# A change to a kernel

A Trainium2 kernel in Tile for eight cores. Each change is traced through the code before it is run; then its result is given, and at the end why.

## The inputs

From the reference program:

~~~python
D_MODEL = 1024
BATCH = 1
SEQ = 256
DEPTH = 1
GRID_W = 64
CTX_LEN = 256
HEAD_DIM = 64
RWKV_WIDTH = D_MODEL
RWKV_HEADS = RWKV_WIDTH // HEAD_DIM
DECAY_LORA = 64
ICLR_LORA = 64
GATE_LORA = 128
GN_EPS = 64e-5
NORM_EPS = 1e-12
CONV_WIDTH = D_MODEL
CONV_GROUPS = CONV_WIDTH // HEAD_DIM
CONV_K = 3
N_EXPERTS = 32
TOP_K = 4
D_FF = D_MODEL
SWIGLU_LIMIT = 7.0
SWIGLU_ALPHA = 1.702
MOE_BLOCK = 256
RMS_EPS = 1e-6
K_OFF = 0
V_OFF = K_OFF + RWKV_WIDTH
DECAY_OFF = V_OFF + RWKV_WIDTH
ICLR_OFF = DECAY_OFF + 2 * DECAY_LORA
STATE_COLS = ICLR_OFF + 2 * ICLR_LORA
R_OFF = STATE_COLS
GLORA_OFF = R_OFF + RWKV_WIDTH
SHIFT_COLS = GLORA_OFF + GATE_LORA
CONV_OFF = SHIFT_COLS
GATE_OFF = CONV_OFF + 3 * CONV_WIDTH
N_IN = GATE_OFF + 2 * D_MODEL
kernel_name = 'hybrid_rwkv7_shortconv_moe_diffusion_block'
~~~

The reference program's inputs, by name, type and shape, before any split over the cores:

~~~text
x: bfloat16 [1, 256, 1024]
c: bfloat16 [1, 1024]
ctx: bfloat16 [1, 256, 1024]
c_ctx: bfloat16 [1024]
w_ada: bfloat16 [1, 1024, 6144]
b_ada: bfloat16 [1, 6144]
norm_pre_mix: bfloat16 [1, 1024]
norm_post_mix: bfloat16 [1, 1024]
norm_pre_ffn: bfloat16 [1, 1024]
norm_post_ffn: bfloat16 [1, 1024]
w_in: bfloat16 [1, 1024, 8576]
mu_shift: bfloat16 [1, 3456]
w0: bfloat16 [1, 2, 1024]
w_decay_up: bfloat16 [1, 2, 64, 1024]
a0: bfloat16 [1, 2, 1024]
w_iclr_up: bfloat16 [1, 2, 64, 1024]
k_k: bfloat16 [1, 1024]
k_a: bfloat16 [1, 1024]
r_k: bfloat16 [1, 16, 64]
w_gate_up: bfloat16 [1, 128, 1024]
ln_x_w: bfloat16 [1, 1024]
ln_x_b: bfloat16 [1, 1024]
conv_w: bfloat16 [1, 3, 1024]
w_out: bfloat16 [1, 1024, 1024]
w_router: bfloat16 [1, 1024, 32]
b_router: bfloat16 [1, 32]
w_exp_in: bfloat16 [1, 32, 1024, 2048]
b_exp_in: bfloat16 [1, 32, 2048]
w_exp_out: bfloat16 [1, 32, 1024, 1024]
b_exp_out: bfloat16 [1, 32, 1024]
~~~

## The kernel

This version passes the check below. Parts that the changes do not touch are left out, as marked.

~~~python
import contextlib
import math
import numpy as np
import concourse.bass as bass
import concourse.tile as tile
from concourse import mybir
BF = mybir.dt.bfloat16
F16 = mybir.dt.float16
F32 = mybir.dt.float32
OP = mybir.AluOpType
AF = mybir.ActivationFunctionType
GROUPS = [list(range(8))]
CEXP = 0.5 * math.exp(-0.5)
LN16 = math.log(16.0)
LN32 = math.log(32.0)
NSLOT = 128
NPRE = 10
NPRE2 = 8
def input_shard_spec():
    a = ("core_a", "core_b", "hbm")
    return {
        "w_ada": (None, None, a), "b_ada": (None, a),
        "w_decay_up": (None, None, None, a), "w_iclr_up": (None, None, None, a),
        "w0": (None, None, a), "a0": (None, None, a),
        "k_k": (None, a), "k_a": (None, a), "r_k": (None, a, None),
        "w_gate_up": (None, None, a), "ln_x_w": (None, a), "ln_x_b": (None, a),
        "conv_w": (None, None, a), "w_out": (None, a, None),
        "w_exp_in": (None, a, None, None), "b_exp_in": (None, a, None),
        "w_exp_out": (None, a, None, None), "b_exp_out": (None, a, None),
    }
def _const_table():
    p = np.arange(128)[:, None]
    f = np.arange(128)[None, :]
    same = (p // 32) == (f // 32)
    st16 = np.zeros((128, 128))
# ... lines 36 to 47 left out
def _sel_table():
    t = np.zeros((128, 8), np.float32)
    p = np.arange(128)
    for j in range(4):
        t[:, j] = p % 4 == j
    t[:, 4] = p % 2 == 0
    t[:, 5] = p % 2 == 1
    t[:, 6] = p < 64
    t[:, 7] = p >= 64
    return t
def kernel(tc, ins, outs):
    nc = tc.nc
    V, S, G, T, SY = nc.vector, nc.scalar, nc.gpsimd, nc.tensor, nc.sync
# ... lines 61 to 65 left out
    def cost(eng, o, fast=False):
        if not hasattr(o, "shape"):
            o = o.ap
        n = 1
        for v in o.shape[1:]:
            n *= v
        load[eng] += 0.04 + n * 0.00086 if eng == "S" else 0.06 + n * (0.0006 if fast else 0.00105)
    def tt(eng, o, a, b, op):
        if eng is V:
            cost("V", o, True)
        return eng.tensor_tensor(out=o, in0=a, in1=b, op=op)
    def ts(eng, o, a, s1, op0, s2=None, op1=None):
        if eng is V:
            cost("V", o, True)
        if op1 is None:
            return eng.tensor_scalar(out=o, in0=a, scalar1=s1, scalar2=None, op0=op0)
        return eng.tensor_scalar(out=o, in0=a, scalar1=s1, scalar2=s2, op0=op0, op1=op1)
    def stt(o, a, s, b, op0, op1):
        cost("V", o)
        return V.scalar_tensor_tensor(out=o, in0=a, scalar=s, in1=b, op0=op0, op1=op1)
    def act(o, i, f, **k):
        cost("S", o)
        return S.activation(o, i, f, **k)
    def mm(o, l, r, start=True, stop=True, **k):
        return T.matmul(o, l, r, start=start, stop=stop, **k)
    def evac(o, i, scale=None, eng=None):
        n = 1
        for v in o.shape[1:]:
            n *= v
        if eng == "S" or eng is None and load["S"] + n * 0.00086 <= load["V"] + n * 0.00105:
            cost("S", o)
            return S.activation(o, i, AF.Copy) if scale is None else act(o, i, AF.Copy, scale=scale)
        cost("V", o)
        return V.tensor_copy(o, i) if scale is None else V.tensor_scalar(out=o, in0=i, scalar1=scale, scalar2=None, op0=OP.mult)
    def after(a, b):
        tc.add_manual_dep(a.ins, b.ins.name, mybir.DependencyInfo(mybir.DependencyClass.NoSync, mybir.DependencyReason.DATA), reason="issue order")
    def rebalance():
        load["V"] = load["S"] = 0.0
    w1 = ins["w_exp_in"][0]
    w2 = ins["w_exp_out"][0]
    with tc.tile_pool(name="glob", bufs=1) as gp, tc.tile_pool(name="wexp", bufs=NPRE) as wp, contextlib.ExitStack() as octx:
        cst = gp.tile([128, 20, 128], F16, name="cst")
        ident = cst[:, C_ID, :]
        x2T = gp.tile([128, 8, 32], F32, name="x2T")
        g2n = gp.tile([128, 8], F32, name="g2n")
        h2all = gp.tile([128, 2, 1024], F16, name="h2all")
        gall = gp.tile([128, 2, 4], F32, name="gall")
        wchunks = {}
        def wsrc(e, part):
            if part < 4:
                fo = 1024 * (part % 2) + 512 * (part // 2)
                return w1[e, :, fo:fo + 512] if isinstance(e, int) else w1[e, :, fo:fo + 512].rearrange("o k f -> (o k) f")
            fo = 512 * (part - 4)
            return w2[e, :, fo:fo + 512] if isinstance(e, int) else w2[e, :, fo:fo + 512].rearrange("o k f -> (o k) f")
        def load_chunk(e, part, wp_=None):
            t = (wp_ or wp).tile([128, 8, 512], BF, name="wc", tag="wc")
            SY.dma_start(t[:], wsrc(e, part).rearrange("(k p) f -> p k f", p=128))
            wchunks[e, part] = t
        with contextlib.ExitStack() as mctx:
            mp = mctx.enter_context(tc.tile_pool(name="mix", bufs=1))
            pp = mctx.enter_context(tc.tile_pool(name="psm", bufs=8, space=bass.MemoryType.PSUM))
            mgc = tc.tile_pool(name="mixg", bufs=1, side="right")
            mgp = mgc.__enter__()
            mwc = tc.tile_pool(name="mixw", bufs=1)
            mw_ = mwc.__enter__()
            mac = tc.tile_pool(name="mixa", bufs=1)
            ma = mac.__enter__()
            def bank(dt=F32):
                return pp.tile([128, 512 if dt == F32 else 1024], dt, name="bk", tag="bk")
            prm = mp.tile([128, 128], BF, name="prm")
            rows = {}
            nrow = [0]
            def prow(key, ap, n, eng):
                rows[key] = nrow[0]
                eng.dma_start(prm[nrow[0]:nrow[0] + n, :], ap)
                nrow[0] += n
            r8 = lambda a: a.rearrange("(k p) -> k p", p=128)
            mu = ins["mu_shift"][0]
            blocks = [("k", 0, 1), ("v", 1024, 1), ("lwa", 2048, 0), ("r", 2304, 1),
                      ("lg", 3328, 0), ("gc", 4480, 1), ("xin", 5504, 1), ("ga", 6528, 1), ("gbr", 7552, 1), ("gb", 3456, 1)]
            wada = ma.tile([128, 8, 768], BF, name="wada", tag="big")
            xt = ma.tile([128, 4, 1024], BF, name="xt")
            xo = mp.tile([32, 1024], BF, name="xo")
            sel = mp.tile([128, 8], F32, name="sel")
            def load_ada(q):
                SY.dma_start(wada[:, 4 * q:4 * q + 4, :],
                             ins["w_ada"][0, 512 * q:512 * q + 512, :].rearrange("(k p) f -> p k f", p=128))
# ... lines 153 to 158 left out
            CC = nrow[0]
# ... lines 160 to 173 left out
            CA = nrow[0]
            wz = {}
            wv = ins["w_in"][0].rearrange("(k p) f -> p k f", p=128)
            wdu = ma.tile([128, 128], BF, name="wdu")
            wiu = ma.tile([128, 128], BF, name="wiu")
            wgu = ma.tile([128, 128], BF, name="wgu")
            def load_z(nm):
                _, off, sh = [b for b in blocks if b[0] == nm][0]
                w = 256 if nm == "lwa" else 128
                t = wz[nm] if nm in wz else (mgp if nm in ("gc", "xin", "ga", "gbr", "gb") else ma).tile([128, 8, w], BF, name="wz_" + nm)
                SY.dma_start(t[:], wv[:, :, bass.ds(off + pid * 128, 128)] if sh else wv[:, :, off:off + w])
                wz[nm] = t
            load_z("k")
            idb = mp.tile([128, 128], BF, name="idb")
            V.tensor_copy(idb[:], ident)
            pc = mp.tile([128, 128], F32, name="pc")
            def col(key, k=0, n=1):
                return pc[:, rows[key] + k:rows[key] + k + n]
            def pcols(a, b):
                pt = bank(BF)
                T.transpose(pt[:, :b], prm[:b, :], idb[:b, :b])
                V.tensor_copy(pc[:, a:b], pt[:, a:b])
            pcols(0, CC)
            sil = ma.tile([128, 8, 2], F16, name="sil")
            tnh = ma.tile([128, 16], F32, name="tnh")
            act(tnh[:], pc[:, :16], AF.Tanh, scale=0.5)
            for s_ in range(2):
                stt(sil[:, :, s_], tnh[:, 8 * s_:8 * s_ + 8], 1.0, pc[:, 8 * s_:8 * s_ + 8], OP.add, OP.mult)
            psm = bank()
            for i in range(6):
                for k in range(8):
                    mm(psm[:, 2 * i:2 * i + 2], wada[:, k, 128 * i:128 * i + 128], sil[:, k, :], k == 0, k == 7)
            modm = ma.tile([128, 6, 2], F32, name="modm")
            ts(V, modm[:], psm[:, :12].rearrange("p (i s) -> p i s", s=2), 0.5, OP.mult)
            tt(V, modm[:], modm[:], col("bada", 0, 6).unsqueeze(2).to_broadcast([128, 6, 2]), OP.add)
            moda = gp.tile([128, 8, 12], F32, name="moda")
# ... lines 210 to 213 left out
            gate_t = ma.tile([128, 8, 256], BF, name="wz_lwa")
# ... lines 215 to 221 left out
            SY.dma_start(cst[:, 1:, :], ctab[:, 1:, :])
            for nm in ("lg", "gc", "xin", "ga", "gbr", "gb"):
                load_z(nm)
            prow("r_k", ins["r_k"][0].flatten().unsqueeze(0), 1, G)
# ... lines 226 to 232 left out
            NR = nrow[0]
            for c in range(2):
                SY.dma_start(xo[16 * c:16 * c + 16, :], ins["x"][0, bass.ds(pid * 16 + 128 * c, 16), :])
            wo = mp.tile([128, 1024], BF, name="wo")
            SY.dma_start(wo[:], ins["w_out"][0])
            wr = mp.tile([128, 8, 32], BF, name="wr")
            G.dma_start(wr[:], ins["w_router"][0].rearrange("(k p) e -> p k e", p=128))
            br = mp.tile([1, 32], BF, name="br")
# ... lines 241 to 244 left out
            gs = mp.tile([128, 8, 2], F32, name="gs")
            for s_ in range(2):
                gs_inst = stt(gs[:, :, s_], mall[:, 8:16, s_], 1.0, col("npm", 0, 8), OP.add, OP.mult)
            nhalf = mp.tile([128, 8], F32, name="nhalf")
            V.memset(nhalf[:], -0.5)
            ss = mp.tile([128, 4], F32, name="ss")
            junk = ma.tile([128, 1024], F16, name="junk")
            rst = mp.tile([128, 4], F32, name="rst")
            dg = ma.tile([128, 4, 128], F16, name="dg")
            bx = ma.tile([128, 2, 6], F32, name="bx")
            ba = ma.tile([128, 2], F32, name="ba")
# ... lines 256 to 270 left out
            hTx = mgp.tile([128, 8, 256], F16, name="hTx")
            hTc = ma.tile([128, 8, 256], F16, name="hTc")
# ... lines 273 to 278 left out
            def zblock(nm, n, w0=0):
                ps = bank()
                sk = dict(skip_group_check=True)
                for k in range(8):
                    if n == 512:
                        mm(ps[:, :256], wz[nm][:, k, w0:w0 + 128], hTc[:, k, :], k == 0, False, **sk)
                    mm(ps[:, n - 256:n], wz[nm][:, k, w0:w0 + 128], hTx[:, k, :], k == 0 and n == 256, k == 7, **sk)
                return ps
            Dm = {}
            def shift_mats(nm, eng):
                n = 256 if nm in ("r", "lg") else 512
                D = ma.tile([128, 7, 128], F16, name="D_" + nm)
                msc = ma.tile([128, 7], F32, name="msc_" + nm)
                m_ = ts(eng, msc[:, 0:6], sel[:, 0:6], col("mu_" + nm), OP.mult)
                after(m_, gs_inst if eng is V else last_pow)
                if eng is V:
                    after(m_, last_dg)
# ... lines 296 to 303 left out
            def zraw(nm, n, w0=0, key=None):
                ps = zblock(nm, n, w0)
                z16 = ma.tile([128, 512], F16, name="z16", tag="z16", bufs=3)
                evac(z16[:, :n], ps[:, :n])
                return z16, n, key or nm
            def shift(zz):
                z16, n, nm = zz
                D = Dm[nm]
# ... lines 312 to 325 left out
            hw0 = mp.tile([128, 4], F32, name="hw0")
            ts(V, hw0[:, 0:2], col("w0", 0, 2), 0.5, OP.mult)
            ts(V, hw0[:, 2:4], col("a0", 0, 2), 0.5, OP.mult)
            cka = mp.tile([128, 1], F32, name="cka")
            ts(V, cka[:], col("k_a"), -1.0, OP.mult, 2.0, OP.add)
            bls = mp.tile([128, 2], F32, name="bls")
            V.memset(bls[:, 0:1], -LN16)
            V.memset(bls[:, 1:2], -LN32)
            b16 = mp.tile([128, 1], F32, name="b16")
            V.memset(b16[:], LN16)
            smask = ma.tile([128, 512], F32, name="smask")
# ... lines 337 to 339 left out
            for d in range(2):
                dl = ma.tile([128, 16], F32, name=f"dl{d}")
# ... lines 342 to 344 left out
            k16 = mw_.tile([128, 512], F16, name="k16")
            v16 = mw_.tile([128, 512], F16, name="v16")
            r16 = mw_.tile([128, 256], F16, name="r16")
            la16 = ma.tile([128, 512], F16, name="la16")
            tl16 = ma.tile([128, 512], F16, name="tl16")
            sg16 = ma.tile([128, 256], F16, name="sg16")
            sel2 = sel[:, 6:8]
            scr = ma.tile([128, 6, 512], F32, name="scr", tag="big")
            ep = mp.tile([128, 2, 16], F32, name="ep")
            At, Bt, Kt, Rt, kd2, ex, tas = [], [], [], [], [], [], []
            dcs = {}
            def decay_a(d):
# ... lines 357 to 361 left out
                C = scr[:, 2 + d, :]
# ... lines 363 to 365 left out
                mc = ma.tile([128, 16], F32, name=f"mc{d}")
                lc = ma.tile([128, 16], F32, name=f"lc{d}")
# ... lines 368 to 374 left out
                if d == 0:
                    tt(G, dl[:, 0:15], mc[:, 1:16], lc[:, 0:15], OP.add)
                else:
                    tt(G, dl[:, 1:8], lc[:, 0:7], mc[:, 1:8], OP.add)
                    tt(G, dl[:, 9:16], lc[:, 8:15], mc[:, 9:16], OP.add)
                    tt(G, dl[:, 0:1], lc[:, 15:16], mc[:, 0:1], OP.add)
                dcs[d] = C, Dx
            def decay_b(d):
                C, Dx = dcs[d]
                eA = ma.tile([128, 512], F16, name=f"eA{d}")
                eB = ma.tile([128, 512], F16, name=f"eB{d}")
                eR = ma.tile([128, 256], F16, name=f"eR{d}")
                if d == 0:
                    act(eB[:], C, AF.Exp, scale=-1.0, bias=bls[:, 1:2])
                    act(eA[:], Dx, AF.Exp)
                    act(eR[:], C[:, 256:], AF.Exp, bias=bls[:, 0:1])
                else:
                    act(eB[:], Dx, AF.Exp, bias=bls[:, 1:2])
                    act(eA[:], C, AF.Exp, scale=-1.0)
# ... lines 394 to 396 left out
            def iclr(d):
                pa = bank()
                mm(pa[:], wiu[64 * d:64 * d + 64, :], la16[64 * d:64 * d + 64, :])
                ta = ma.tile([128, 512], F16, name=f"ta{d}")
                act(ta[:], pa[:], AF.Tanh, scale=0.5, bias=hw0[:, 2 + d:3 + d])
                kd = mw_.tile([128, 512], F16, name=f"kd{d}")
                act(kd[:], ta[:], AF.Identity, scale=col("k_a"), bias=cka[:])
                tt(V, kd[:], kd[:], k16[:], OP.mult)
                tas.append(ta)
                kd2.append(kd)
# ... lines 407 to 414 left out
            ksq = ma.tile([128, 512], F32, name="ksq")
            act(ksq[:], psk[:], AF.Square, scale=col("k_k"))
            evac(k16[:], psk[:], eng="S")
            kq = ma.tile([128, 512], F16, name="kq")
# ... lines 419 to 424 left out
            kn = mw_.tile([128, 8], F32, name="kn")
# ... lines 426 to 435 left out
            kne = ma.tile([128, 8, 64], F16, name="kne")
# ... lines 437 to 440 left out
            kk16 = mw_.tile([128, 512], F16, name="kk16")
# ... lines 442 to 444 left out
            for d in range(2):
                eA, eB, eR = ex[d]
                at = mw_.tile([128, 512], F16, name=f"at{d}")
                bt = mw_.tile([128, 512], F16, name=f"bt{d}")
                kt = mw_.tile([128, 512], F16, name=f"kt{d}")
                rt = mw_.tile([128, 256], F16, name=f"rt{d}")
# ... lines 451 to 461 left out
            g1n = mp.tile([128, 8], F32, name="g1n")
            tt(V, g1n[:], mall[:, 16:24, 0], col("npo", 0, 8), OP.mult)
            gs2 = mp.tile([128, 8], F32, name="gs2")
            stt(gs2[:], mall[:, 32:40, 0], 1.0, col("npf", 0, 8), OP.add, OP.mult)
            tt(V, g2n[:], mall[:, 40:48, 0], col("nqf", 0, 8), OP.mult)
            sh2 = mall[:, 24:32, 0]
            raw = {}
            psg = bank()
            mm(psg[:, :256], wgu[:], sg16[:])
            gg = mw_.tile([128, 256], F16, name="gg")
            evac(gg[:], psg[:, :256], eng="S")
            for nm in ("gc", "xin", "gb", "ga", "gbr"):
                raw[nm] = mw_.tile([128, 256], F16, name="raw_" + nm)
            def gate_block(nm):
                psl = zblock(nm, 256)
                if nm in ("ga", "gbr"):
                    act(raw[nm][:], psl[:, :256], AF.Tanh, scale=0.5)
                else:
                    evac(raw[nm][:], psl[:, :256], eng="S")
            epsc = gp.tile([128, 2], F32, name="epsc")
            G.memset(epsc[:, 0:1], 1e-6)
            G.memset(epsc[:, 1:2], 64e-5 / 256)
            dum = gp.tile([128, 2], F32, name="dum")
# ... lines 485 to 492 left out
            cv = mw_.tile([128, 256], F16, name="cv")
            bvl = raw["ga"]
            rb = raw["xin"]
            rkc = mp.tile([128, 1], F32, name="rkc")
            def branch_a():
                u16 = raw["gc"]
                tt(V, u16[:], u16[:], raw["xin"][:], OP.mult)
                ts(V, cv[:], u16[:], col("conv", 1), OP.mult)
                stt(cv[:, 1:], u16[:, :255], col("conv", 0), cv[:, 1:], OP.mult, OP.add)
            def branch_b():
                u16 = raw["gc"]
                stt(cv[:, :255], u16[:, 1:], col("conv", 2), cv[:, :255], OP.mult, OP.add)
                tt(V, cv[:], raw["gb"][:], cv[:], OP.mult)
                stt(cv[:], raw["gbr"][:], 1.0, cv[:], OP.add, OP.mult)
            def branch_c():
                stt(gg[:], raw["ga"][:], 1.0, gg[:], OP.add, OP.mult)
                ts(V, rkc[:], col("r_k"), 0.25, OP.mult)
                tt(V, rb[:], kd2[0][:, 256:], kd2[1][:, 256:], OP.add)
                stt(rb[:], rb[:], rkc[:], r16[:], OP.mult, OP.mult)
            def branch_d():
                psb = bank()
                mm(psb[:, :256], cst[:, C_BLK, :], rb[:])
                tt(V, bvl[:], psb[:, :256], v16[:, 256:], OP.mult)
                stt(bvl[:], bvl[:], col("ln_x_b"), gg[:], OP.add, OP.mult)
                tt(V, cv[:], cv[:], bvl[:], OP.add)
                ts(V, gg[:], gg[:], col("ln_x_w"), OP.mult)
            mac.__exit__(None, None, None)
            mkc = tc.tile_pool(name="mixk", bufs=1, reuse_waits="tile")
            mk_ = mkc.__enter__()
            mbc = tc.tile_pool(name="mixb", bufs=1, reuse_waits="tile")
            mb_ = mbc.__enter__()
            RHS = mk_.tile([128, 2, 2, 4, 128], F16, name="RHS")
            Btok = mk_.tile([128, 2, 4, 128], F16, name="Btok")
            Ktok = mk_.tile([128, 2, 4, 128], F16, name="Ktok")
            Vtok = mk_.tile([128, 4, 128], F16, name="Vtok")
            def tok_v():
                pv = bank(F16)
                for i in range(4):
                    T.transpose(pv[:, 128 * i:128 * i + 128], v16[:, 128 * i:128 * i + 128], ident)
                evac(Vtok[:].rearrange("p i c -> p (i c)"), pv[:, :512], eng="S")
            def tok(d, which):
                src = (At, Bt, Kt)[which][d]
                pv = bank(F16)
                for i in range(4):
                    T.transpose(pv[:, 128 * i:128 * i + 128], src[:, 128 * i:128 * i + 128], ident)
                if which == 0:
                    evac(RHS[:, :, d, :, 0:64], pv[:, :512].rearrange("p (i h c) -> p h i c", i=4, h=2), eng="S")
                else:
                    evac((None, Btok, Ktok)[which][:, d, :, :].rearrange("p i c -> p (i c)"), pv[:, :512], eng="S")
            rebalance()
            nWZ = mk_.tile([128, 2, 2, 4, 128], F16, name="nWZ")
            PT = mk_.tile([128, 2, 2, 2, 128], F16, name="PT")
            QT = mk_.tile([128, 2, 2, 2, 128], F16, name="QT")
            GT = mk_.tile([128, 2, 2, 128], F16, name="GT")
            M16 = mk_.tile([128, 2, 16, 64], F16, name="M16")
            N16 = mk_.tile([128, 2, 16, 64], F16, name="N16")
            S0 = mk_.tile([128, 2, 16, 64], F16, name="S0")
            I4 = ident.unsqueeze(1).to_broadcast([128, 4, 128])
            sk = dict(skip_group_check=True)
            def cm(c0, flip=False):
                m_ = cst[:, c0 + 1:c0 - 1:-1, :] if flip else cst[:, c0:c0 + 2, :]
                return m_.unsqueeze(2).to_broadcast([128, 2, 2, 128])
            def masked(o, ps, c0, flip=False, eng=V):
                return tt(eng, o, ps, cm(c0, flip), OP.mult)
            def v4(ps):
                return ps[:].rearrange("p (d i c) -> p d i c", d=2, i=2)
            def qn(ap4):
                return ap4.rearrange("p d i c -> p (d i c)")
            def q4(t, q):
                return t[:, q // 2, q % 2, :]
            units = {}
            def tl4(nm, ph, h, bufs=1):
                return mb_.tile([128, 2, 2, 128], F16, name=f"{nm}{h}{ph}", tag=f"{nm}{h}{ph}", bufs=bufs)
            def unit_a(ph, h):
                hs = slice(64 * h, 64 * h + 64)
                psA = bank()
                for q in range(4):
                    d, ii = q // 2, q % 2
                    sl = slice(128 * (2 * ph + ii), 128 * (2 * ph + ii) + 128)
                    mm(psA[:, 128 * q:128 * q + 128], At[d][hs, sl], Bt[d][hs, sl])
                Lm = tl4("Lm", ph, h)
                masked(Lm[:], v4(psA), C_STR)
                X1 = tl4("E", ph, h)
                masked(X1[:], Lm[:], C_OFF)
                ofs = []
                for lv in range(4):
                    of = tl4(f"of{lv}", ph, h)
                    if lv == 0:
                        masked(of[:], Lm[:], C_OFF + 2)
                    ofs.append(of)
                X = tl4("X", ph, h, 2)
                tt(G, X[:].rearrange("p d i c -> p (d i) c"), X1[:].rearrange("p d i c -> p (d i) c"), I4, OP.add)
                units.setdefault(ph, {})[h] = [Lm, X1, X, None, ofs]
            def unit_of(ph, h, lv):
                masked(units[ph][h][4][lv][:], units[ph][h][0][:], C_OFF + 2 + 2 * lv, eng=G)
            def unit_t(ph, h):
                u = units[ph][h]
                psT = bank(F16)
                for q in range(4):
                    T.transpose(psT[:, 128 * q:128 * q + 128], q4(u[1], q), ident)
                Y = tl4("Y", ph, h, 2)
                tt(V, Y[:].rearrange("p d i c -> p (d i) c"), psT[:, :512].rearrange("p (q c) -> p q c", q=4), I4, OP.add)
                u[3] = Y
            def unit_b(ph, h):
                hs = slice(64 * h, 64 * h + 64)
                psB = bank()
                for q in range(4):
                    d, ii = q // 2, q % 2
                    sl = slice(128 * (2 * ph + ii), 128 * (2 * ph + ii) + 128)
                    mm(psB[:, 128 * q:128 * q + 128], Kt[d][hs, sl], At[d][hs, sl])
                Bm = tl4("Bm", ph, h)
                masked(Bm[:], v4(psB), C_STR, flip=True)
                return Bm
            def unit_v(ph, h, Bm):
                hs = slice(64 * h, 64 * h + 64)
                psV = bank()
                for q in range(4):
                    mm(psV[:, 64 * q:64 * q + 64], q4(Bm, q), Vtok[:, 2 * ph + q % 2, hs])
                evac(RHS[:, h, :, 2 * ph:2 * ph + 2, 64:128], psV[:, :256].rearrange("p (d i c) -> p d i c", d=2, i=2))
            def level_e(ph, lv):
                for h in range(2):
                    u = units[ph][h]
                    psE = bank()
                    for q in range(4):
                        mm(psE[:, 128 * q:128 * q + 128], q4(u[4][lv], q), q4(u[3], q))
                    E = tl4("E", ph, h, 1)
                    tt(V, E[:].rearrange("p d i c -> p (d i) c"), psE[:].rearrange("p (q c) -> p q c", q=4), I4, OP.add)
                    u.append(E)
            def level_xy(ph, lv):
                for h in range(2):
                    u = units[ph][h]
                    E = u.pop()
                    X = u[2]
                    psY = bank()
                    for q in range(4):
                        mm(psY[:, 128 * q:128 * q + 128], q4(X, q), q4(E, q))
                    Yn = tl4("Y", ph, h, 2)
                    evac(qn(Yn[:]), psY[:])
                    if lv < 3:
                        psX = bank()
                        for q in range(4):
                            mm(psX[:, 128 * q:128 * q + 128], q4(E, q), q4(X, q))
                        Xn = tl4("X", ph, h, 2)
                        evac(qn(Xn[:]), psX[:])
                        u[2] = Xn
                    u[3] = Yn
            def apply_t(ph):
                for h in range(2):
                    Y = units[ph][h][3]
                    psW = bank()
                    for q in range(4):
                        mm(psW[:, 128 * q:128 * q + 128], q4(Y, q), RHS[:, h, q // 2, 2 * ph + q % 2, :])
                    evac(nWZ[:, h, :, 2 * ph:2 * ph + 2, :], psW[:].rearrange("p (d i c) -> p d i c", d=2, i=2), -1.0)
            def pq(h):
                hs = slice(64 * h, 64 * h + 64)
                psP, psQ = bank(), bank()
                for q in range(4):
                    d, ii = q // 2, q % 2
                    sl = slice(256 + 128 * ii, 384 + 128 * ii)
                    rs = slice(128 * ii, 128 * ii + 128)
                    mm(psP[:, 128 * q:128 * q + 128], Bt[d][hs, sl], Rt[d][hs, rs])
                    mm(psQ[:, 128 * q:128 * q + 128], Kt[d][hs, sl], Rt[d][hs, rs])
                masked(PT[:, h], v4(psP), C_INC)
                masked(QT[:, h], v4(psQ), C_INC)
            def chunk_mn(ph, j):
                js = slice(32 * j, 32 * j + 32)
                psM, psN = bank(), bank()
                mm(psM[:, :256].rearrange("p (q c) -> p q c", q=4), ident, cst[:, C_ST16, 0:64].unsqueeze(1).to_broadcast([128, 4, 64]), True, False, **sk)
                for h in range(2):
                    hs = slice(64 * h, 64 * h + 64)
                    for q in range(4):
                        d, i = q // 2, 2 * ph + q % 2
                        mm(psM[hs, 64 * q:64 * q + 64], nWZ[js, h, d, i, 0:64], Btok[js, d, i, hs], False, True, tile_position=(32 * j, 64 * h), **sk)
                        mm(psN[hs, 64 * q:64 * q + 64], Ktok[js, d, i, hs], Vtok[js, i, hs], True, False, tile_position=(32 * j, 64 * h))
                        mm(psN[hs, 64 * q:64 * q + 64], Btok[js, d, i, hs], nWZ[js, h, d, i, 64:128], False, True, tile_position=(32 * j, 64 * h))
                for t_, p_ in ((M16, psM), (N16, psN)):
                    tv = t_[:].rearrange("p d (i j) c -> p d i j c", j=4)
                    evac(tv[:, :, 2 * ph:2 * ph + 2, j, :], p_[:, :256].rearrange("p (d i c) -> p d i c", d=2, i=2))
            orders = [list(range(16)), list(range(7, -1, -1)) + list(range(15, 7, -1))]
            def chain(step):
                for d in range(2):
                    c, cn = orders[d][step], orders[d][step + 1]
                    if step == 0:
                        ts(V, S0[:, d, cn, :], N16[:, d, c, :], ep[:, d, c:c + 1], OP.mult)
                        continue
                    pS = bank()
                    mm(pS[:, :64], ident, N16[:, d, c, :], True, False, **sk)
                    for h in range(2):
                        hs = slice(64 * h, 64 * h + 64)
                        mm(pS[hs, :64], M16[hs, d, c, :], S0[hs, d, c, :], False, h == 1, tile_position=(64 * h, 64 * h), **sk)
                    if d == 0:
                        ts(V, S0[:, d, cn, :], pS[:, :64], ep[:, d, c:c + 1], OP.mult)
                    else:
                        act(S0[:, d, cn, :], pS[:, :64], AF.Copy, scale=ep[:, d, c:c + 1])
            def gt():
                psG = bank()
                for d in range(2):
                    mm(psG[:, 256 * d:256 * d + 256], ident, Rt[d][:], d == 0, False, **sk)
                for h in range(2):
                    hs = slice(64 * h, 64 * h + 64)
                    for q in range(4):
                        d, ii = q // 2, q % 2
                        mm(psG[hs, 128 * q:128 * q + 128], nWZ[:, h, d, 2 + ii, 0:64], PT[:, h, d, ii, :], False, True, **sk)
                evac(GT[:].rearrange("p d i c -> p (d i c)"), psG[:])
            for ph in range(2):
                for h in range(2):
                    unit_a(ph, h)
            for lv in range(1, 4):
                for ph in range(2):
                    for h in range(2):
                        unit_of(ph, h, lv)
            for ph in range(2):
                for h in range(2):
                    unit_t(ph, h)
            tok_v()
            level_e(0, 0)
            tok(0, 0)
            tok(1, 0)
            level_xy(0, 0)
            level_e(1, 0)
            gate_block("gc")
            level_e(0, 1)
            level_xy(1, 0)
            b0 = [unit_b(0, h) for h in range(2)]
            level_xy(0, 1)
            level_e(1, 1)
            for h in range(2):
                unit_v(0, h, b0[h])
            gate_block("xin")
            level_e(0, 2)
            level_xy(1, 1)
            tok(0, 1)
            tok(0, 2)
            level_xy(0, 2)
            level_e(1, 2)
            b1 = [unit_b(1, h) for h in range(2)]
            level_e(0, 3)
            level_xy(1, 2)
            tok(1, 1)
            tok(1, 2)
            for h in range(2):
                unit_v(1, h, b1[h])
            level_xy(0, 3)
            level_e(1, 3)
            gate_block("gb")
            apply_t(0)
            level_xy(1, 3)
            gate_block("ga")
            chunk_mn(0, 0)
            chunk_mn(0, 3)
            chain(0)
            apply_t(1)
            mbc.__exit__(None, None, None)
            gate_block("gbr")
            mgc.__exit__(None, None, None)
            act(dum[:, 0:1], raw["gbr"][:, 0:1], AF.Abs_reciprocal_sqrt)
            wp2 = octx.enter_context(tc.tile_pool(name="wexp2", bufs=NPRE2, side="right", reuse_waits="tile"))
            for e, p_ in order[NPRE:NPRE + NPRE2]:
                load_chunk(e, p_, wp2)
            chunk_mn(0, 1)
            chunk_mn(0, 2)
            chain(1)
            fill = [lambda: pq(0), lambda: chunk_mn(1, 0), lambda: chunk_mn(1, 3), lambda: pq(1), lambda: chunk_mn(1, 1), lambda: chunk_mn(1, 2)]
            for step in range(2, 8):
                chain(step)
                fill.pop(0)()
            py = [bank(), bank()]
            pyv = [p_[:, :128].rearrange("p (i c) -> p i c", i=2) for p_ in py]
            def y_intra(h, ii):
                hs = slice(64 * h, 64 * h + 64)
                for d in range(2):
                    mm(pyv[h][:, ii, :], QT[:, h, d, ii, :], Vtok[:, 2 + ii, hs], d == 0 and ii == 0, False, **sk)
                    mm(pyv[h][:, ii, :], PT[:, h, d, ii, :], nWZ[:, h, d, 2 + ii, 64:128], False, False, **sk)
            def y_state(step):
                for d in range(2):
                    c = orders[d][step] - 8
                    ii, j = c // 4, c % 4
                    for h in range(2):
                        hs = slice(64 * h, 64 * h + 64)
                        mm(pyv[h][32 * j:32 * j + 32, ii, :], GT[hs, d, ii, 32 * j:32 * j + 32], S0[hs, d, 8 + c, :],
                           False, step == 15 and d == 1, tile_position=(64 * h, 32 * j), **sk)
            fill = [gt, lambda: (y_intra(0, 0), y_intra(0, 1), branch_a()), lambda: (y_intra(1, 0), y_intra(1, 1), branch_b()), branch_c, branch_d]
            for step in range(8, 15):
                chain(step)
                if fill:
                    fill.pop(0)()
                else:
                    for s_ in ([8, 9, 10, 11, 12] if step == 13 else [step - 1]):
                        y_state(s_)
            y_state(14)
            y_state(15)
            bst = mk_.tile([128, 2, 2, 6], F32, name="bst")
            bag = mk_.tile([128, 2, 2, 2], F32, name="bag")
            rsd = mk_.tile([128, 2, 2], F32, name="rsd")
            yn = mk_.tile([128, 2, 128], F16, name="yn")
            for ii in range(2):
                for h in range(2):
                    V.bn_stats(bst[:, ii, h, :], pyv[h][:, ii, :])
            for ii in range(2):
                for h in range(2):
                    V.bn_aggr(bag[:, ii, h, :], bst[:, ii, h, :])
            act(rsd[:], bag[:, :, :, 1], AF.Abs_reciprocal_sqrt, bias=epsc[:, 1:2])
            for ii in range(2):
                for h in range(2):
                    ts(V, yn[:, ii, 64 * h:64 * h + 64], pyv[h][:, ii, :], bag[:, ii, h, 0:1], OP.subtract, rsd[:, ii, h:h + 1], OP.mult)
            pyt = bank(F16)
            for ii in range(2):
                T.transpose(pyt[:, 128 * ii:128 * ii + 128], yn[:, ii, :], ident)
            mg = mp.tile([128, 256], F16, name="mg")
            tt(V, mg[:], pyt[:, :256], gg[:], OP.mult)
            tt(V, mg[:], mg[:], cv[:], OP.add)
            mkc.__exit__(None, None, None)
            mwc.__exit__(None, None, None)
            md_ = mctx.enter_context(tc.tile_pool(name="mixc", bufs=1, reuse_waits="tile"))
            mo_ = octx.enter_context(tc.tile_pool(name="moei", bufs=1, side="right", reuse_waits="tile"))
            binT = mo_.tile([128, 4, 128], BF, name="binT")
            G.memset(binT[:], 0.0)
            SY.dma_start(binT[:16], ins["b_exp_in"][0].rearrange("e (r p) -> r e p", p=128))
            boT = mo_.tile([128, 4, 128], BF, name="boT")
            G.memset(boT[:], 0.0)
            SY.dma_start(boT[:8], ins["b_exp_out"][0].rearrange("e (r p) -> r e p", p=128))
            idb16 = mo_.tile([128, 16], BF, name="idb16")
            G.tensor_copy(idb16[:], cst[:, C_ID, :16])
            onb = mo_.tile([128, 1], BF, name="onb")
            G.memset(onb[:], 1.0)
            x2o = mo_.tile([32, 1024], F16, name="x2o")
            gsu = [mo_.tile([128, 3, 512], F16, name=f"gsu{i}") for i in range(2)]
            yTs = mo_.tile([128, 8, NSLOT], F16, name="yTs")
            for t_ in gsu + [yTs]:
                G.memset(t_[:], 0.0)
            mxs = md_.tile([128, 8, 8, 32], F16, name="mxs")
            mxr = md_.tile([128, 8, 256], F16, name="mxr")
            for dp in range(4):
                po = bank()
                for dd in range(2):
                    dt = 2 * dp + dd
                    mm(po[:, 256 * dd:256 * dd + 256], wo[:, 128 * dt:128 * dt + 128], mg[:])
                evac(mxs[:, :, 2 * dp:2 * dp + 2, :].rearrange("p s d (c q) -> p (d c) s q", c=2), po[:].rearrange("p (j s q) -> p j s q", j=4, s=8), 0.5, eng="SV"[dp % 2])
            with tc.collective(replica_groups=GROUPS, shared_outs=[mxr[:]], sems=1, stream="mix") as cc:
                cc.remote_dma_broadcast_einops(mxr[:], mxs[:].rearrange("p s d t -> p s (d t)"), remote_sem=cc.sems[0], rearrange="R p S f -> S p R f")
                cc.wait_inc(cc.sems[0], 16, acquire=[mxr[:]])
            xoT = md_.tile([128, 8, 32], F32, name="xoT")
            px = bank(BF)
            for k in range(8):
                T.transpose(px[:, 32 * k:32 * k + 32], xo[:, 128 * k:128 * k + 128], idb[:32, :32])
            V.tensor_copy(xoT[:].rearrange("p k t -> p (k t)"), px[:, :256])
            def colrms(pool, pbank, src, nm):
                sq = pool.tile([128, 256], BF, name="sq" + nm)
                act(sq[:], src, AF.Square)
                p1 = pbank()
                for k in range(8):
                    mm(p1[:, :32], cst[:, C_ONE, :], sq[:, 32 * k:32 * k + 32], k == 0, k == 7)
                rc = pool.tile([128, 32], F32, name="rc" + nm)
                act(rc[:], p1[:, :32], AF.Abs_reciprocal_sqrt, scale=1.0 / 1024, bias=epsc[:, 0:1])
                return rc, rc[:].unsqueeze(1).to_broadcast([128, 8, 32])
            def kb(ap):
                return ap.unsqueeze(2).to_broadcast([128, 8, 32])
            wide = cst[:, 0:4, :].rearrange("p a b -> p (a b)")
            wr32 = md_.tile([128, 8, 32], F32, name="wr32")
            V.tensor_copy(wr32[:], wr[:])
            def warm(n, t_=None):
                t_ = [bank(), bank()]
                for i in range(n):
                    mm(t_[i % 2][:], ident, wide)
            warm(7)
            pmx = bank()
            for r in range(8):
                mm(pmx[:, :256], ident, mxr[:, r, :], r == 0, r == 7)
            pmv = pmx[:, :256].rearrange("p (k t) -> p k t", k=8)
            _, rb1 = colrms(md_, bank, pmx[:, :256], "a")
            tt(V, x2T[:], pmv, kb(g1n[:]), OP.mult)
# ... lines 864 to 866 left out
            x2h = md_.tile([128, 8, 32], F16, name="x2h")
            G.tensor_copy(x2h[:], x2T[:])
            h2T = md_.tile([128, 8, 32], F32, name="h2T")
# ... lines 870 to 872 left out
            h2h = md_.tile([128, 8, 32], F16, name="h2h")
            V.tensor_copy(h2h[:], h2T[:])
            act(dum[0:32, 1:2], rc2[0:32, 0:1], AF.Exp, scale=0.0)
            pl = bank()
            mm(pl[:32, :32], cst[0:1, C_ONE, :32], br[:], True, False)
# ... lines 878 to 890 left out
            mx8 = md_.tile([32, 8], F32, name="mx8")
            gte = md_.tile([32, 32], F32, name="gte")
            gsm = md_.tile([32, 1], F32, name="gsm")
            h2o = md_.tile([32, 1024], F16, name="h2o")
# ... lines 895 to 898 left out
            after(h_, e_)
            after(act(dum[0:32, 0:1], mx8[:, 0:1], AF.Sigmoid, scale=0.0), h_)
            V.tensor_copy(h2o[:, 512:], ptk[1][:32, 0:512])
            stt(gte[:], pl[:32, :32], mx8[:, 3:4], gte[:], OP.is_ge, OP.mult)
# ... lines 903 to 914 left out
        with tc.tile_pool(name="moe", bufs=1, reuse_waits="tile") as ep_, tc.tile_pool(name="pse", bufs=1, space=bass.MemoryType.PSUM) as pq:
            rebalance()
            def bank2(dt=F32):
                return pq.tile([128, 512 if dt == F32 else 1024], dt, name="bq", tag="bq", bufs=2)
            pxt = [pq.tile([128, 512], F32, name=f"pxt{i}") for i in range(2)]
            pgt = [pq.tile([128, 512], F32, name=f"pgt{i}") for i in range(4)]
            for e, p_ in order[NPRE + NPRE2:]:
                load_chunk(e, p_)
            msk4 = ep_.tile([128, 2, 4], F16, name="msk4")
# ... lines 924 to 930 left out
            cnt = ep_.tile([1, 5], mybir.dt.int32, name="cnt")
            ts(V, cnt[:, 0:4], pp_[0:1, 8:12], float(NSLOT), OP.min, 1.0, OP.max)
            V.tensor_reduce(cnt[:, 4:5], pp_[0:1, 8:12], axis=mybir.AxisListType.X, op=OP.max)
            ET = mybir.EngineType
# ... lines 935 to 937 left out
            def shapes(e):
                one, slots, four = cregs[T]
                return T.move_shape([T.shape_register(3 * e + i) for i in range(3)],
                                    [[(one, nreg[e]), (one, one), (one, one), (one, one)],
                                     [(one, nreg[e]), (slots, four), (one, one), (one, one)],
                                     [(0, nreg[e]), (one, four), (one, one), (one, one)]])
            def shapes2(e):
                for q_ in (V, S):
                    one, slots, four = cregs[q_]
                    q_.move_shape([q_.shape_register(e)], [[(one, nreg[e]), (slots, four), (one, one), (one, one)]])
            shapes(0)
            def dv(q_, e, ap):
                return ap.rearrange("p (f s) -> p f s", f=4).shape_from_register(q_.shape_register(e))
            pos = ep_.tile([128, 2, 4], F32, name="pos")
            stt(pos[:].rearrange("p c e -> p (c e)"), pp_[:, :8], 1.0, msk4[:].rearrange("p c e -> p (c e)"), OP.add, OP.mult)
            ts(V, pos[:], pos[:], -1.0, OP.add)
            Sel = ep_.tile([128, 2, 4, NSLOT], BF, name="Sel")
            SelT = ep_.tile([128, 4, 256], F16, name="SelT")
            iota = cst[:, C_IOTA, :]
            def select(e, p_):
                for c in range(2):
                    i_ = ts(V, Sel[:, c, e, :], iota, p_(c), OP.is_equal)
                return i_
            def select_t(e):
                sg = ep_.tile([128, 2, NSLOT], F16, name="SelG", tag="SelG", bufs=2)
                pt_ = bank2(F16)
                for c in range(2):
                    ts(V, sg[:, c, :], iota, pos[:, c, e:e + 1], OP.is_equal, gall[:, c, e:e + 1], OP.mult)
                    T.transpose(pt_[:, 128 * c:128 * c + 128], sg[:, c, :], ident)
                evac(SelT[:, e, :], pt_[:, :256], eng="S")
            ye = ep_.tile([128, 4, 1024], F16, name="ye")
            xes = {}
            def gather(e):
                xe = ep_.tile([128, 8, NSLOT], BF, name="xe", tag="xe", bufs=2)
                sr = T.shape_register(3 * e)
                for hf in range(2):
# ... lines 974 to 978 left out
                    if hf == 0:
                        V.tensor_copy(dv(V, e, ov), dv(V, e, pxt[hf][:]))
                    else:
                        S.activation(dv(S, e, ov), dv(S, e, pxt[hf][:]), AF.Copy)
                xes[e] = xe
            acs = {}
            sigs = []
            def gate_up(e, hf):
                xe = xes[e]
                if hf == 0:
                    acs[e] = ep_.tile([128, 8, NSLOT], BF, name="ac", tag="ac", bufs=2)
                s1, s2, s3 = (T.shape_register(3 * e + i) for i in range(3))
                g_, s_, u_ = (gsu[hf][:, i, :] for i in range(3))
                for w in range(2):
                    pg = pgt[2 * hf + w]
# ... lines 994 to 998 left out
                    if w == 0:
                        ts(V, dv(V, e, g_), dv(V, e, pg[:]), 7.0, OP.min)
                        sigs.append(S.activation(dv(S, e, s_), dv(S, e, g_), AF.Sigmoid, scale=1.702))
                    else:
                        ts(V, dv(V, e, u_), dv(V, e, pg[:]), 7.0, OP.min, -7.0, OP.max)
                        ts(V, dv(V, e, u_), dv(V, e, u_), 1.0, OP.add)
                tt(V, u_, u_, g_, OP.mult)
                tt(V, acs[e][:, 4 * hf:4 * hf + 4, :].rearrange("p k s -> p (k s)"), u_, s_, OP.mult)
            def down(e):
                sr = T.shape_register(3 * e)
                for n in range(2):
# ... lines 1010 to 1017 left out
                    if n == 0:
                        V.tensor_copy(dv(V, e, ov), dv(V, e, py[:]))
                    else:
                        S.activation(dv(S, e, ov), dv(S, e, py[:]), AF.Copy)
            def down_t(e):
                for n in range(2):
                    pt_ = bank2(F16)
                    for dd in range(4):
                        T.transpose(pt_[:, 128 * dd:128 * dd + 128], yTs[:, 4 * n + dd, :], ident)
                    evac(ye[:, e, 512 * n:512 * n + 512], pt_[:, :512], eng="VS"[n])
            wp2_row = ep_.tile([1, 2048], BF, name="brow", tag="y4")
            borow = ep_.tile([1, 1024], BF, name="borow", tag="z2")
            s0_ = select(0, lambda c: pos[:, c, 0:1])
            for l_ in loads:
                if l_.ins.engine == ET.DVE:
# ... lines 1033 to 1038 left out
            for e in range(1, 4):
                select(e, lambda c: pos[:, c, e:e + 1])
            def rest():
                wb = [p_.tile([128, 8, 512], BF, name="wc", tag="wc") for p_ in (wp, wp, wp, wp, wp2, wp2)]
                sc, sd = (wp2.tile([128, 4096], F16, name="wc", tag="wc") for _ in range(2))
                brow = wp2_row[:]
                with tc.For_i(0, 4, 1) as ei:
# ... lines 1046 to 1050 left out
                    pg2 = ep_.tile([128, 2, 2], F32, name="pg2")
# ... lines 1052 to 1112 left out
            fxs = ep_.tile([128, 8, 8, 32], F16, name="fxs", tag="x4")
            fxr = ep_.tile([128, 8, 256], F16, name="fxr")
# ... lines 1115 to 1128 left out
            with tc.If(cmax > NSLOT, preferred_fallthrough_block=False):
                rest()
            act(dum[0:32, 0:1], fxs[0:32, 0, 0, 0:1], AF.Abs_reciprocal_sqrt, scale=0.0, bias=epsc[0:32, 0:1])
            with tc.collective(replica_groups=GROUPS, shared_outs=[fxr[:]], sems=1, stream="ffn") as cc:
                cc.remote_dma_broadcast_einops(fxr[:], fxs[:].rearrange("p s d t -> p s (d t)"), remote_sem=cc.sems[0], rearrange="R p S f -> S p R f")
# ... lines 1134 to 1139 left out
            sqc = ep_.tile([128, 256], BF, name="sqc")
            act(sqc[:], pmx[:, :256], AF.Square)
            fo16 = ep_.tile([128, 8, 32], F16, name="fo16")
# ... lines 1143 to 1146 left out
            rcc = ep_.tile([32, 1], F32, name="rcc")
            act(rcc[:], prs[:32, 0:1], AF.Abs_reciprocal_sqrt, scale=1.0 / 1024, bias=epsc[:32, 0:1])
            oo = ep_.tile([32, 1024], BF, name="oo", tag="z2")
            for hf in range(2):
# ... lines 1151 to 1155 left out
            oall = ep_.tile([128, 2, 1024], BF, name="oall", tag="x4")
# ... lines 1157 to 1164 left out
~~~

## The check

Each version is built for the chip and then run in the instruction-level simulator with its race detector on. The run must end, and the outputs must be finite and agree with the reference within bounds. A version can fail by a data race, a semaphore race, a deadlock, NaN or inf, wrong values, a read of memory that it has not written, or a refusal by the build. The simulator fills memory that was never written with NaN and refuses most reads of bytes that still belong to an earlier tile. Tile gives a tile its slot at its first write; tiles of one tag take their slots in the order in which the code first writes them, while other ready work may be reordered; a deadlock over slots is found when the kernel is built.

## Change 1, to the kernel above

~~~diff
--- before.py
+++ after.py
@@ -694,14 +694,17 @@
                         d, ii = q // 2, q % 2
                         mm(psG[hs, 128 * q:128 * q + 128], nWZ[:, h, d, 2 + ii, 0:64], PT[:, h, d, ii, :], False, True, **sk)
                 evac(GT[:].rearrange("p d i c -> p (d i c)"), psG[:])
+            def release_gates():
+                mbc.__exit__(None, None, None)
+                gate_block("gbr")
+                mgc.__exit__(None, None, None)
+                act(dum[:, 0:1], raw["gbr"][:, 0:1], AF.Abs_reciprocal_sqrt)
             for ph in range(2):
                 for h in range(2):
                     unit_a(ph, h)
-            for lv in range(1, 4):
-                for ph in range(2):
+                for lv in range(1, 4):
                     for h in range(2):
                         unit_of(ph, h, lv)
-            for ph in range(2):
                 for h in range(2):
                     unit_t(ph, h)
             tok_v()
@@ -709,53 +712,54 @@
             tok(0, 0)
             tok(1, 0)
             level_xy(0, 0)
-            level_e(1, 0)
+            b0 = [unit_b(0, h) for h in range(2)]
+            level_e(0, 1)
             gate_block("gc")
-            level_e(0, 1)
-            level_xy(1, 0)
-            b0 = [unit_b(0, h) for h in range(2)]
             level_xy(0, 1)
-            level_e(1, 1)
             for h in range(2):
                 unit_v(0, h, b0[h])
-            gate_block("xin")
+            level_e(1, 0)
             level_e(0, 2)
-            level_xy(1, 1)
+            level_xy(1, 0)
+            level_xy(0, 2)
             tok(0, 1)
             tok(0, 2)
-            level_xy(0, 2)
+            level_e(0, 3)
+            level_e(1, 1)
+            level_xy(0, 3)
+            level_xy(1, 1)
+            apply_t(0)
             level_e(1, 2)
-            b1 = [unit_b(1, h) for h in range(2)]
-            level_e(0, 3)
-            level_xy(1, 2)
-            tok(1, 1)
-            tok(1, 2)
-            for h in range(2):
-                unit_v(1, h, b1[h])
-            level_xy(0, 3)
-            level_e(1, 3)
-            gate_block("gb")
-            apply_t(0)
-            level_xy(1, 3)
-            gate_block("ga")
             chunk_mn(0, 0)
             chunk_mn(0, 3)
             chain(0)
+            b1 = [unit_b(1, h) for h in range(2)]
+            level_xy(1, 2)
+            chunk_mn(0, 1)
+            chunk_mn(0, 2)
+            chain(1)
+            tok(1, 1)
+            tok(1, 2)
+            chain(2)
+            for h in range(2):
+                unit_v(1, h, b1[h])
+            chain(3)
+            gate_block("xin")
+            level_e(1, 3)
+            chain(4)
+            gate_block("gb")
+            chain(5)
+            level_xy(1, 3)
+            chain(6)
+            gate_block("ga")
+            chain(7)
             apply_t(1)
-            mbc.__exit__(None, None, None)
-            gate_block("gbr")
-            mgc.__exit__(None, None, None)
-            act(dum[:, 0:1], raw["gbr"][:, 0:1], AF.Abs_reciprocal_sqrt)
+            release_gates()
             wp2 = octx.enter_context(tc.tile_pool(name="wexp2", bufs=NPRE2, side="right", reuse_waits="tile"))
             for e, p_ in order[NPRE:NPRE + NPRE2]:
                 load_chunk(e, p_, wp2)
-            chunk_mn(0, 1)
-            chunk_mn(0, 2)
-            chain(1)
-            fill = [lambda: pq(0), lambda: chunk_mn(1, 0), lambda: chunk_mn(1, 3), lambda: pq(1), lambda: chunk_mn(1, 1), lambda: chunk_mn(1, 2)]
-            for step in range(2, 8):
-                chain(step)
-                fill.pop(0)()
+            chunk_mn(1, 0)
+            chunk_mn(1, 3)
             py = [bank(), bank()]
             pyv = [p_[:, :128].rearrange("p (i c) -> p i c", i=2) for p_ in py]
             def y_intra(h, ii):
@@ -771,13 +775,13 @@
                         hs = slice(64 * h, 64 * h + 64)
                         mm(pyv[h][32 * j:32 * j + 32, ii, :], GT[hs, d, ii, 32 * j:32 * j + 32], S0[hs, d, 8 + c, :],
                            False, step == 15 and d == 1, tile_position=(64 * h, 32 * j), **sk)
-            fill = [gt, lambda: (y_intra(0, 0), y_intra(0, 1), branch_a()), lambda: (y_intra(1, 0), y_intra(1, 1), branch_b()), branch_c, branch_d]
+            fill = [lambda: (chunk_mn(1, 1), chunk_mn(1, 2)), lambda: pq(0), lambda: pq(1), gt, lambda: (y_intra(0, 0), y_intra(0, 1), branch_a(), branch_b()), lambda: (y_intra(1, 0), y_intra(1, 1), branch_c(), branch_d())]
             for step in range(8, 15):
                 chain(step)
                 if fill:
                     fill.pop(0)()
                 else:
-                    for s_ in ([8, 9, 10, 11, 12] if step == 13 else [step - 1]):
+                    for s_ in range(8, 14):
                         y_state(s_)
             y_state(14)
             y_state(15)
~~~

### Trace

1. The diff, hunk by hunk.
 - Hunk 1a adds `release_gates`, holding the exits of `mixb` and `mixg`, `gate_block("gbr")` and the `dum` activation.
 - Hunk 1b merges the start loops: per phase, `unit_a`, then the `unit_of` levels, then `unit_t`. Tags Lm, E, of0 to of3, X, Y; PSUM tag bk.
 - Hunk 2 reorders `level_e`, `level_xy`, `unit_b`, `unit_v`, `tok`, `apply_t`, `chunk_mn`, `chain` and the gate blocks. Buffers RHS, Btok, Ktok, nWZ, M16, N16, S0 and raw. Chains 0 to 7 now precede `apply_t(1)`; `pq` and phase 1's `chunk_mn` move later.
 - Hunk 3 changes the second `fill` list and the `y_state` range. Buffers PT, QT, GT, the two py banks, raw, cv, gg.

2. Hunk 1b. Does the merged loop overwrite X1 before `unit_t` reads it? X1 and the later E share tag `E{h}{ph}` with bufs=1. Phase 0 runs `unit_a(0,0)`, `unit_a(0,1)`, levels 1 to 3 of `unit_of`, then `unit_t(0,0)`, `unit_t(0,1)`; phase 1 the same on its own tags. The first E of either phase comes from `level_e`, after both phases. `unit_of` reads `units[ph][h][0]`, which `unit_a` stored for both h. `T.transpose(psT[...], q4(u[1], q), ident)` therefore still precedes every reuse of the E slot.

3. Hunk 2, the per-phase level order. Does each `u.pop()` find an E? Phase 0 goes e0, xy0, e1, xy1, e2, xy2, e3, xy3, `apply_t(0)`. Phase 1 goes e0, xy0, e1, xy1, e2, xy2, e3, xy3, `apply_t(1)`. Each append meets its pop. X and Y have bufs=2 and the live pair is old and new; E has one slot and its readers, in `level_xy`, precede the next E. The index lists agree, so no slot cycle arises here.

4. Hunk 2, RHS. Who writes the two column halves before `apply_t`? `tok(0, 0)` and `tok(1, 0)` write `RHS[:, :, d, :, 0:64]` for d=0 and 1, for all i. `unit_v(0, h, b0[h])` writes `RHS[:, h, :, 0:2, 64:128]` after `level_xy(0, 1)`, before `apply_t(0)`. `unit_v(1, h, b1[h])` writes i=2 and 3 before `apply_t(1)`. Vtok comes from `tok_v()` ahead of all. RHS is whole for each reader.

5. Hunk 2, Btok and Ktok. Are both directions written before `chunk_mn(0, 0)`? In `tok(d, which)` the first argument is the direction: `(None, Btok, Ktok)[which][:, d, :, :]`. Before the chunk, the new order has only `tok(0, 1)`, which writes Btok[:, 0], and `tok(0, 2)`, which writes Ktok[:, 0]. The old order also had `tok(1, 1)` and `tok(1, 2)` before `chunk_mn(0, 0)`; now they follow `chain(1)`.
 Run `chunk_mn(0, 0)`: js = 0:32. For h=0, q=0 gives d=0, i=0; q=1 gives d=0, i=1; both read written bytes. q=2 gives `d, i = q // 2, 2 * ph + q % 2` = 1, 0, and the line `mm(psM[hs, 64 * q:64 * q + 64], nWZ[js, h, d, i, 0:64], Btok[js, d, i, hs], ...)` reads Btok[0:32, 1, 0, 0:64]. The next matmul reads Ktok[0:32, 1, 0, 0:64]. q=3 reads i=1 of the same halves.

6. Does anything else write Btok[:, 1] or Ktok[:, 1] earlier? Both names are made by `mk_.tile([128, 2, 4, 128], F16, ...)` directly before `tok_v`; no memset or other store follows in the printed lines between there and the chunk. The first argument of `tok` might be mistaken for the phase, but the passing order has calls with d=0 and d=1 for each `which`, and the transpose covers `for i in range(4)`, so one call fills every i of one direction only.

7. Could scheduling put `tok(1, 1)` before the chunk anyway? Tile tracks accesses in the order the code traces them. A read traced first makes the later store a write-after-read, so the evacuation of `tok(1, 1)` is held behind the matmul. The order is forced the wrong way. The Trainium skill has MATMULs start and complete in program order. Btok already has its slot from `tok(0, 1)`, so the matmul proceeds rather than waiting.

8. What lies in those bytes? `mixk` opens after `mac.__exit__`, so the half is either never-written SBUF or the remains of `mixa` tiles. In either case the read is of memory not written as this tile. All four phase-0 chunks, (0,0), (0,3), (0,1) and (0,2), make this read: j selects partitions 32j to 32j+31, and each has q=2 and 3. By the TensorE page of the Trainium skill the matmul contracts over those partitions, so the d=1 columns of psM and psN would carry the garbage into M16 and N16, had the run continued.

9. Remaining part of hunk 2, `chain`. Chunk indices: `chain(0)` reads N16 at c=0 and c=7, from chunks (0,0) and (0,3). `chain(1)` reads c=1 and c=6, from (0,1) and (0,2). `chain(4)` reads c=4 and c=3. `chain(7)` reads c=7 and c=0 and writes S0 at cn=8 and 15. All lie in phase 0, so moving these ahead of `apply_t(1)` is sound in indices; only the d=1 values are bad through step 5.

10. Hunk 1a and the gates. `release_gates` runs after `apply_t(1)`, the last reader of phase 1's Y, so closing `mixb` is in order. `gate_block` for gc, xin, gb, ga and gbr all precede `mgc.__exit__`, and wz and hTx stay allocated until then. `wexp2` still opens after that exit.

11. Hunk 3. `chunk_mn(1, 0)` and `chunk_mn(1, 3)` precede `chain(8)`, which reads c=8 and c=15; `chunk_mn(1, 1)` and `(1, 2)` are popped at step 8, before `chain(9)` reads c=9 and 14. `pq(0)` and `pq(1)` at steps 9 and 10 precede `gt` at 11, then `y_intra` at 12 and 13. Six entries empty the list at step 13; step 14 takes `range(8, 14)`, after which `y_state(14)` and `y_state(15)` follow: each of 8 to 15 once. `branch_a` reads raw gc and xin before `branch_c` overwrites `rb`, which is raw xin. GT, PT, QT and S0 all have earlier writers.

12. Weighing. Steps 2 to 4 and 9 to 11 close on their printed lines. Step 5 is certain on every schedule: the first direction-1 matmul of `chunk_mn(0, 0)` reads Btok[:, 1] ahead of its only writer. It comes before any arithmetic consequence could reach an output, so the refused or uninitialised read is met first and NaN or wrong values would only follow it. The forecast is a failure by a read of unwritten memory.

Verdict before the run: it reads memory that it has not written, or goes out of bounds (chance of passing: 2 in 100).

### Result

The version read memory that it had not written, or went out of bounds.

~~~text
concourse.bass_interp.WorkerFailure: Worker process crashed during simulation: 1 (exit code 1), 2 (exit code 1), 3 (exit code 1), 4 (exit code 1), 5 (exit code 1), 6 (exit code 1), 7 (exit code 1), 8 (exit code 1)
Worker 1 raised RuntimeError: Attempt to read data for sbuf tensor Btok_736 (id: 131) accessed memory that's potentially conflicting with
- scr_450 (line 352, id: 83)
(The other workers' errors are in this exception's `raised`, and on stderr.)
~~~

## Trying a fix

Step 5 found it: worker 1's read of Btok_736 (id 131) is the direction-1 read, meeting bytes of scr_450 (id 83), a `mixa` tile. `tok(1, 1)` and `tok(1, 2)` must precede `chunk_mn(0, 0)`; beside direction 0's calls they serve all chunks.

~~~diff
--- before.py
+++ after.py
@@ -725,4 +725,6 @@
             tok(0, 1)
             tok(0, 2)
+            tok(1, 1)
+            tok(1, 2)
             level_e(0, 3)
             level_e(1, 1)
@@ -739,6 +741,4 @@
             chunk_mn(0, 2)
             chain(1)
-            tok(1, 1)
-            tok(1, 2)
             chain(2)
             for h in range(2):
~~~

Each `tok` call fills all four i of its direction, so both halves of Btok and Ktok are written before any `chunk_mn`. Bt[1] and Kt[1] are complete by then, and the two calls only move, so the number of PSUM banks taken is unchanged. The remaining risk is a second fault behind the first, in the moved chains, the gate blocks or the late `y_state` calls; their printed indices agree, so a pass is likely. Chance of passing: 88 in 100.

The patched version passed the check.

The run confirms that, with all four `tok` calls ahead of `chunk_mn(0, 0)`, nothing else in change 1 fails the check; the patched version was not run on a chip. The patch cures the fault. It gives up only the late place of `tok(1, 1)` and `tok(1, 2)` between `chain(1)` and `chain(2)`. They could also stand after `level_xy(0, 3)`, still before the first chunk. No hunk was tested alone.

## Why change 1 failed

The deciding rule is in the code: each direction's half of `Btok` and `Ktok` must be written before the first chunk, because `chunk_mn` loops over both directions whatever its phase. In the original kernel all four calls preceded `chunk_mn(0, 0)`, which protected these lines. The message names no instruction; the q=2 matmul of that chunk is likely the reader.

A chip would be harmed (not run): Tile's recorded order puts the late store behind the read, so the matmuls would contract leftover bytes into M16 and N16 for d=1.

The trace in hindsight. Step 5 decided it: "q=2 gives `d, i = q // 2, 2 * ph + q % 2` = 1, 0", with the direction-1 writers moved behind `chain(1)`. Step 6 ruled out another writer, and step 7 showed that scheduling cannot bring the store forward. Step 8 left open whether the bytes were never written or were remains of `mixa`; the message settles it for the reported bytes. Steps 9 and 11 hold on a recount of the chunk indices and the six `fill` entries, and the patched version's pass agrees with them.

To carry over. When a reordering interleaves phases, check for each moved producer which index its argument selects, and run every consumer's inner loop over that index: a consumer named by phase may read both directions.
